# A change to a kernel

A Trainium2 kernel in Tile. Each change is traced through the code before it is run; then its result is given, and at the end why.

## The inputs

From the reference program:

~~~python
D_MODEL = 2048
BATCH = 1
SEQ = 256
DEPTH = 2
N_META = 16
BLOCK = 128
FRONT_PAD = (-N_META) % BLOCK
N_A_LAYERS = DEPTH // 2
N_B_LAYERS = DEPTH - N_A_LAYERS
RWKV_HEAD = 64
RWKV_HEADS = D_MODEL // RWKV_HEAD
LORA_DECAY = 96
LORA_ICLR = 96
LORA_VRES = 64
LORA_GATE = 256
SB_HEAD = 128
SB_HEADS = D_MODEL // SB_HEAD
D_FF = -(-8 * D_MODEL // (3 * 256)) * 256
RMS_EPS = 1e-6
GN_EPS = 64e-5
kernel_name = 'hybrid_rwkv7_stickbreaking_yoco'
_drawn_inputs = setup_inputs
def setup_inputs(seed: int = 0) -> dict:
    key = jax.random.key(seed)
    ks = iter(jax.random.split(key, 48))
    f32 = jnp.float32
    def nrm(shape, scale):
        return jax.random.normal(next(ks), shape, f32) * scale
    def unif(shape, lo, hi):
        return jax.random.uniform(next(ks), shape, f32, lo, hi)
    D, F, NA, NB = D_MODEL, D_FF, N_A_LAYERS, N_B_LAYERS
    d_in = D ** -0.5
    d_out = D ** -0.5 * (2 * DEPTH) ** -0.5
    return {
        'x': nrm((BATCH, SEQ, D), 1.0),
        'meta_tokens': nrm((N_META, D), 1.0),
        'mix_norm_g': 1.0 + nrm((DEPTH, D), 0.02),
        'ffn_norm_g': 1.0 + nrm((DEPTH, D), 0.02),
        'ffn_w_gate': nrm((DEPTH, D, F), d_in),
        'ffn_w_up': nrm((DEPTH, D, F), d_in),
        'ffn_w_down': nrm((DEPTH, F, D), F ** -0.5 * (2 * DEPTH) ** -0.5),
        'rwkv_mu': unif((NA, 6, D), 0.0, 1.0),
        'rwkv_w_r': nrm((NA, D, D), d_in),
        'rwkv_w_k': nrm((NA, D, D), d_in),
        'rwkv_w_v': nrm((NA, D, D), d_in),
        'rwkv_w_o': nrm((NA, D, D), d_out),
        'rwkv_dec_w0': unif((NA, D), -6.0, -1.0),
        'rwkv_dec_w1': nrm((NA, D, LORA_DECAY), d_in),
        'rwkv_dec_w2': nrm((NA, LORA_DECAY, D), 0.1 * LORA_DECAY ** -0.5),
        'rwkv_a_w0': nrm((NA, D), 0.1),
        'rwkv_a_w1': nrm((NA, D, LORA_ICLR), d_in),
        'rwkv_a_w2': nrm((NA, LORA_ICLR, D), 0.1 * LORA_ICLR ** -0.5),
        'rwkv_g_w1': nrm((NA, D, LORA_GATE), d_in),
        'rwkv_g_w2': nrm((NA, LORA_GATE, D), LORA_GATE ** -0.5),
        'rwkv_k_k': 0.85 + nrm((NA, D), 0.02),
        'rwkv_k_a': 1.0 + nrm((NA, D), 0.02),
        'rwkv_r_k': nrm((NA, RWKV_HEADS, RWKV_HEAD), 0.1),
        'rwkv_gn_w': 1.0 + nrm((NA, D), 0.02),
        'rwkv_gn_b': nrm((NA, D), 0.02),
        'rwkv_v_w0': 1.0 + nrm((NA - 1, D), 0.1),
        'rwkv_v_w1': nrm((NA - 1, D, LORA_VRES), d_in),
        'rwkv_v_w2': nrm((NA - 1, LORA_VRES, D), 0.1 * LORA_VRES ** -0.5),
        'kv_norm_g': 1.0 + nrm((D,), 0.02),
        'sb_w_k': nrm((D, D), d_in),
        'sb_w_v': nrm((D, D), d_in),
        'sb_k_gain': 1.0 + nrm((SB_HEAD,), 0.02),
        'sb_w_q': nrm((NB, D, D), d_in),
        'sb_q_gain': 1.0 + nrm((NB, SB_HEAD), 0.02),
        'sb_w_o': nrm((NB, D, D), d_out),
    }
def setup_inputs(seed=0):
    import zlib
    import numpy as np
    out = dict(_drawn_inputs(seed))
    spreads = {}
    factors = {'mix_norm_g': 5.106,
     'ffn_norm_g': 40.744,
     'rwkv_dec_w1': 64.0,
     'rwkv_dec_w2': 64.0,
     'rwkv_a_w0': 4.422,
     'rwkv_a_w1': 4.77,
     'rwkv_a_w2': 4.758,
     'rwkv_k_k': 200.0,
     'rwkv_k_a': 8.0,
     'rwkv_gn_w': 200.0,
     'rwkv_gn_b': 200.0,
     'kv_norm_g': 200.0,
     'sb_k_gain': 200.0,
     'sb_q_gain': 200.0,
     'rwkv_dec_w0': 3.689}
    for name, (base, spread) in spreads.items():
        noise = np.random.default_rng([zlib.crc32(name.encode()), seed]).standard_normal(out[name].shape)
        drawn = base * np.exp(spread * noise) if base else spread * noise
        out[name] = jnp.asarray(drawn.astype(out[name].dtype))
    for name, factor in factors.items():
        out[name] = (out[name] * factor).astype(out[name].dtype)
    return out
~~~

## The kernel

This version passes the check below. Parts that the changes do not touch are left out, as marked.

~~~python
import math
from contextlib import ExitStack, nullcontext
import numpy as np
import concourse.bacc as bacc
import concourse.bass as bass
import concourse.tile as tile
from concourse import mybir
from concourse.bass_utils import run_bass_kernel_spmd
F32 = mybir.dt.float32
F32R = mybir.dt.float32r
AF = mybir.ActivationFunctionType
ALU = mybir.AluOpType
PSUM = bass.MemoryType.PSUM
D = 2048
NK = D // 128
META = 16
SEQ = 256
T = META + SEQ
F = 5632
NQ = 4
FB = F // 128 // NQ
HD = 64
C = 64
NCH = 4
RMS_EPS = 1e-6
GN_EPS = 64e-5
DEC_C = -math.exp(-0.5)
VEC = ["mu0", "mu1", "mu2", "mu3", "mu4", "mu5", "dec_w0", "a_w0", "k_k", "k_a", "r_k",
       "gn_w", "gn_b", "g_mix0", "g_ffn0", "g_kv", "g_mix1", "g_ffn1"]
NV = len(VEC) * NK + 2
CONST = {}
ALIAS = {"kk": "ld"}
NRAW = 4
NWHL = 6
G0 = 4
NWX = 10
NSQ = 3
RSTEP = 4
NXL = 7
LEAD = 4
DRAIN = {13: 18 / 32, 14: 27 / 32, 15: 1.0}
# ... lines 42 to 48 stand in the diff
NTAIL = 2
NWARM = 8
KHEAD = 13
KPOOL = 6
ASTRIDE = 2
ASTEP = 4
BUFS = {n: 2 for n in "BK AR0 G An Tt X AK BV0".split()}
BUFS.update(ARV=3, bv=3, pe=4)
def _consts():
    cols = []
    pos = 0
    def put(name, a):
        nonlocal pos
        a = np.asarray(a, np.float32).reshape(128, -1)
        CONST[name] = (pos, a.shape[1])
        cols.append(a)
        pos += a.shape[1]
    p = np.arange(128)
    i64 = np.arange(64)
    blk = (p[:, None] // 64 == p[None, :] // 64).astype(np.float32)
    put("ident", np.eye(128))
    put("cen", np.eye(128) - blk / 64)
    put("blk", blk)
    put("blk64", blk / 64)
    pi = p[:, None] % 64
    eye64 = (pi == i64[None, :])
    put("eye64", eye64)
    strict = pi < i64[None, :]
    incl = pi <= i64[None, :]
    put("mask2", np.concatenate([incl, strict], 1))
    i16 = np.arange(META)
    m0 = np.zeros((128, 3, META))
    for h in (0, 64):
        for r in (0, 32):
            m0[h + r:h + r + META, 0:2] = (i16[:, None] < i16[None, :])[:, None]
            m0[h + r:h + r + META, 2] = i16[:, None] <= i16[None, :]
# ... lines 85 to 95 left out
    reset[META::C] = 0
# ... lines 97 to 102 left out
    q = np.arange(SEQ) + META
    a0 = p[:, None] < q[None, :]
    a1 = (128 + p[:, None]) < q[None, 112:]
    k2 = 144 + p[:, None]
    a2 = (k2 >= 256) & (k2 < q[None, 240:])
# ... lines 108 to 112 left out
class Turns:
    def __init__(self, pools):
        self.pools, self.n = pools, 0
    def tile(self, *args, **kw):
        self.n ^= 1
        kw["tag"] = "b"
        return self.pools[1 - self.n].tile(*args, **kw)
class Builder:
# ... lines 121 to 130 left out
    def cst(self, name):
        o, n = CONST[name]
        t = self.consts
        if o >= NC1:
            t, o = self.consts2, o - NC1
        return t[:, o:o + n]
# ... lines 137 to 144 left out
    def parts(self, src, nk, m):
        nc = self.nc
        step = max(1, 512 // m)
        for j0 in range(0, nk, 2 * step):
# ... lines 149 to 151 left out
            for k0 in range(j0, j1, step):
                k1 = min(j1, k0 + step)
                n = (k1 - k0) * m
                self.turn[2] ^= 1
                if self.wx and self.turn[2]:
# ... lines 157 to 160 left out
                part = raw[:, (k0 - j0) * m:(k1 - j0) * m]
                nc.scalar.copy(hi, part)
                nc.vector.tensor_tensor(lo, part, hi.bitcast(F32), ALU.subtract)
                yield [(hi[:, k * m:(k + 1) * m], lo[:, k * m:(k + 1) * m]) for k in range(k1 - k0)]
    def mmbank(self):
        self.turn[0] ^= 1
        pool, tag = (self.pfr, "fr") if self.wide and self.turn[0] else (self.pmm, "mm")
        return pool.tile([128, 512], F32, name="mm", tag=tag)
    def scbank(self, name):
        self.turn[1] ^= 1
        pool, tag = (self.psd, "sd") if self.turn[1] else (self.psc, "sc")
        return pool.tile([128, 512], F32, name=name, tag=tag)
    def mm3k(self, out, w, x, first, last):
        mm = self.nc.tensor.matmul
        if len(x) == 2:
            mm(out, w[0], x[0], start=first, stop=False)
            mm(out, w[0], x[1], start=False, stop=False)
            return mm(out, w[1], x[0], start=False, stop=last)
        n = x[0].shape[1]
        mm(out[:, :n], w[1], x[0], start=first, stop=False, skip_group_check=True)
        return mm(out, w[0], x[2], start=False, stop=last, skip_group_check=True)
    def scaled(self, dst, out, rs):
        V, n = self.nc.vector, dst.shape[1]
# ... lines 184 to 187 left out
        self.nc.scalar.copy(c, out[:, n:])
        V.tensor_tensor(dst, out[:, :n], c, ALU.add)
        V.tensor_tensor(dst, dst, rs, ALU.mult)
    def added(self, h, out):
        n = h.shape[1]
        for c in range(0, out.shape[1], n):
            self.nc.vector.tensor_tensor(h, h, out[:, c:c + n], ALU.add)
    def whl_pair(self, part):
# ... lines 196 to 199 left out
        self.cast = nc.scalar.copy(hi, part)
# ... lines 201 to 208 left out
    def proj_pair(self, srcs, acts):
        parts = [self.parts(src, NK, 128) for src in srcs]
        out = [self.mmbank()[:, :acts[0][-1].shape[1]] for _ in srcs]
        k = 0
        for ws in zip(*parts):
            for i in range(len(ws[0])):
                for o, w in zip(out, ws):
# ... lines 216 to 231 left out
    def split(self, src, pool, engine=None):
        nc = self.nc
        x = self.pair_tile(pool, src.shape[1])
        nc.scalar.copy(x[0], src)
        self.low_part = (engine or nc.vector).tensor_tensor(x[1], src, x[0].bitcast(F32), ALU.subtract)
        return x
    def split_gain(self, src, g, pool):
        nc = self.nc
        x = self.pair_tile(pool, src.shape[1])
        nc.scalar.activation(x[0], src, AF.Copy, scale=g)
        nc.vector.scalar_tensor_tensor(x[1], src, g, x[0].bitcast(F32), ALU.mult, ALU.subtract)
        return x
    def build(self):
        tc, nc = self.tc, self.nc
        with ExitStack() as ctx:
# ... lines 247 to 254 left out
            for n in ("pmm", "pfr", "psc", "psd"):
# ... lines 256 to 258 left out
                self.bank.update({f"{n}{i}": x for i, x in enumerate(two)})
            self.wide = False
            self.turn = [0, 0, 0]
# ... lines 262 to 267 left out
            with ExitStack() as c2:
# ... lines 269 to 274 left out
                self.kr = c2.enter_context(tc.tile_pool(name="kr", bufs=NK))
# ... lines 276 to 285 left out
                self.ffn(1, META)
    def load_tokens(self):
        nc = self.nc
        nc.scalar.dma_start(self.vecs, self.a["vecs"])
        self.hn = [self.xs2.tile([128, T + 1], F32, name="hn", tag="s") for _ in range(NK)]
        self.x2 = [self.xs1.tile([128, 2 * T], F32, name="xx", tag="hl") for _ in range(NK // 2)]
# ... lines 292 to 295 left out
    def vectors(self):
# ... lines 297 to 308 left out
        self.one = self.dv[:, b + 2:b + 3]
# ... lines 310 to 315 left out
        nc.vector.tensor_scalar(self.dv[:, 2 * NK:3 * NK], v16("k_a"), -1.0, 2.0,
                                ALU.mult, ALU.add)
# ... lines 318 to 320 left out
        nc.vector.tensor_scalar(self.dv[:, 3 * NK:9 * NK], self.vecs[:, 0:6 * NK], -1.0, 1.0,
                                ALU.mult, ALU.add)
# ... lines 323 to 328 left out
    def time_mix(self):
# ... lines 330 to 344 left out
        with ExitStack() as ctx:
            sp = ctx.enter_context(tc.tile_pool(name="sp", bufs=1, reuse_waits="tile"))
            self.dq = nc.sync
            self.static = []
            self.s2 = []
            zero = sp.tile([128, 2, 2, 2, 64], F32, name="zero", tag="X", bufs=BUFS["X"])
            zero = zero.rearrange("p a b c t -> p (a b c t)")[:, :325]
            nc.gpsimd.memset(zero, 0.0)
            for i in range(2):
                st = {}
                for n, w in (("V0", 64),):
                    st[n] = sp.tile([128, w], F32, name=f"{n}_{i}", tag=f"{n}_{i}")
# ... lines 357 to 363 left out
            for t, n in zip(self.blk, ("blk", "blk64")):
                nc.scalar.copy(t, self.cst(n))
# ... lines 366 to 368 left out
            with tc.manual_schedule(engines={mybir.EngineType.PE, mybir.EngineType.SP}):
# ... lines 370 to 373 left out
    def prologue(self, hid):
        tc, nc, a = self.tc, self.nc, self.a
        V, A = nc.vector, nc.scalar
        with ExitStack() as ctx:
# ... lines 378 to 389 left out
            for _ in range(NWARM):
                nc.tensor.matmul(warm[:, :128], od, od, start=True, stop=True)
            for k in range(0, NK, 2):
# ... lines 393 to 395 left out
                V.tensor_tensor(s2, sq[:, :T], sq[:, T:], ALU.add)
                nc.tensor.matmul(ss[:, :T], od, s2, start=k == 0, stop=k == NK - 2)
            for _ in range(NWARM):
# ... lines 399 to 403 left out
            A.activation(r, r, AF.Exp, scale=-0.5)
            V.tensor_tensor(rn, r, r, ALU.mult)
            V.scalar_tensor_tensor(rn, ms, RMS_EPS, rn, ALU.add, ALU.mult)
            V.scalar_tensor_tensor(rn, rn, -3.0, r, ALU.add, ALU.mult)
            def mixed(i, k, out):
                u = pt.tile([128, T], F32, name="u", tag="u", bufs=NSQ)
                A.mul(u, hn[k][:, :T], self.vec(f"mu{i}", k))
                V.scalar_tensor_tensor(out, hn[k][:, 1:], self.vec(f"om{i}", k), u, ALU.mult, ALU.add)
            def mix(i, k, pool):
# ... lines 413 to 417 left out
                A.copy(hi, x)
# ... lines 419 to 447 left out
            A.copy(sel, self.cst("sel"))
            kq = [self.psc.tile([128, 512], F32, name="kq", tag="sc") for _ in range(2)]
            self.k = []
            self.rkd = self.dram.tile([32, T], F32, name="rkd", tag="rkd", bufs=1)
            def key_out(m, ps):
                kt = self.kp.tile([128, T], F32, name="kt", tag="kp")
                A.copy(kt, ps)
# ... lines 455 to 458 left out
                A.activation(s2, kt, AF.Square, scale=self.vec("k_k", m))
                if m < NK - 1:
                    hs = pt.tile([128, 2 * T], F32R, name="hs", tag="hs", bufs=1)
                    A.copy(hs[:, :T], s2)
# ... lines 463 to 472 left out
            def head_sq(m, s2):
                o = 14 - 2 * (m % 8)
                out = kq[m // 8][:, :T]
                if m == NK - 1:
                    nc.tensor.matmul(out[:32], self.cst("sel")[:, o:o + 32], s2, start=False,
# ... lines 478 to 487 left out
            def key_norm(i, t):
# ... lines 489 to 491 left out
                A.activation(rk, rk, AF.Exp, scale=-0.5)
# ... lines 493 to 500 left out
            def hsplit(t, name):
# ... lines 502 to 504 left out
                A.copy(hi, t)
                V.tensor_tensor(lo, t, hi.bitcast(F32), ALU.subtract)
                return hi, lo
            def rest():
# ... lines 509 to 535 left out
                for i, name in ((1, "dec_w1"), (4, "a_w1")):
# ... lines 537 to 540 left out
                    else:
                        A.copy(t, bk[i, 0][:96, :T])
                        self.ha = hsplit(t, name)
                for j in range(2):
                    g = xtile()
                    A.activation(g, bk[5, j][:, :T], AF.Tanh, scale=0.5)
                    V.tensor_scalar(g, g, 0.5, 0.5, ALU.mult, ALU.add)
# ... lines 548 to 553 left out
            for m in range(G0, NK):
                key_out(m, self.proj(a["w_k"][m], xk))
                for _ in range(RSTEP):
# ... lines 557 to 575 left out
    def rstd_of(self, ms):
# ... lines 577 to 581 left out
        nc.scalar.activation(r[:, :n], r[:, :n], AF.Exp, scale=-0.5)
        self.newton(r[:, :n], ms, RMS_EPS, t[:, :n])
        return r[:, :n]
    def newton(self, r, x, eps, t):
        V = self.nc.vector
        V.tensor_tensor(t, r, r, ALU.mult)
        V.scalar_tensor_tensor(t, x, eps, t, ALU.add, ALU.mult)
        V.tensor_scalar(t, t, -0.5, 1.5, ALU.mult, ALU.add)
        V.tensor_tensor(r, r, t, ALU.mult)
    def scan(self, sp):
        self.sp = sp
        self.turn[1] = 0
        self.rot = (self.pfr, "fr"), (self.psc, "sc"), (self.psd, "sd")
        self.steady = False
# ... lines 596 to 609 left out
        self.latest = self.outputs = None
        self.load_low(None, pairs[0])
        for n in range(-3, NK):
            get = lambda i: pairs.get(n + i)
            A, M, B, C = get(0), get(1), get(2), get(3)
            if n == -1:
                fill(10)
            f = fill if C else lambda k: fill(k * DRAIN[n])
            self.steady = 0 <= n <= JOINED
            if self.steady:
                self.period(n, A, M, B, C, get(4), f)
                continue
            if n == NK - 1:
                self.rot = self.rot[-1:]
            if M:
                M.inverse(n != -1)
            if A or C:
                self.split_low(A, C)
# ... lines 628 to 656 left out
            if C:
                C.lora()
            if B:
                (f if C else fill)(1)
                B.bonus()
# ... lines 662 to 665 left out
            if B and n + 2 == NK - 1:
                self.rot = self.rot[1:]
# ... lines 668 to 699 left out
            if M:
                if B and A:
                    self.turn[1] += 1
# ... lines 703 to 712 left out
    def period(self, n, A, M, B, C, D, f):
        M.inverse()
        self.split_low(A, C)
# ... lines 716 to 720 left out
        marks.append(B.mark)
        B.scores(1)
        if n > 0:
            A.apply()
            marks.append(A.mark)
        B.chunk0(A.cb)
# ... lines 727 to 732 left out
        marks.append(A.mark)
        self.moved = self.last
        self.split_low_rest(A, C)
        A.states()
        A.step(1)
        if n > 0:
            M.left(16)
            marks.append(M.mark)
# ... lines 741 to 754 left out
        B.bonus()
        A.squares = A.parts(A.sq)
        C.lora()
# ... lines 758 to 775 left out
        for x in C.received:
# ... lines 777 to 781 left out
        A.gate("k0")
# ... lines 783 to 786 left out
    def load_low(self, A, C):
        if not (A or C):
# ... lines 789 to 791 left out
        if C:
            p = C.p
            nc.sync.dma_start(self.low[:, :256], a["lora2"][p][:, :256])
            C.rn = C.t272("rn")
            nc.sync.dma_start(C.rn, self.rkd[2 * p:2 * p + 2].unsqueeze(1).to_broadcast([2, 64, T]))
        if A:
            nc.sync.dma_start(self.low[:, 256:], a["lora2"][A.p][:, 256:512])
    def split_low(self, A, C):
        c = slice(0 if C else 256, 512 if A else 256)
        h = self.l2.tile([128, 512], F32R, name="w2h", tag="w2h", bufs=1)
        l = self.l2.tile([128, 512], F32R, name="w2l", tag="w2l", bufs=1)
        hi = self.nc.scalar.copy(h[:, c], self.low[:, c])
        nosync = mybir.DependencyInfo(mybir.DependencyClass.NoSync, mybir.DependencyReason.DATA)
        self.low_parts = h, l, c, nosync
        if not self.steady:
            self.split_low_rest(A, C)
        if self.latest and not (self.steady and A.p):
            self.tc.add_manual_dep(hi.ins, self.latest.ins.name, nosync,
                                   reason="weights that land late")
    def split_low_rest(self, A, C):
        h, l, c, nosync = self.low_parts
        lo = self.nc.vector.tensor_tensor(l[:, c], self.low[:, c], h[:, c].bitcast(F32), ALU.subtract)
        if self.steady:
            self.tc.add_manual_dep(lo.ins, self.moved.ins.name, nosync,
                                   reason="behind the transition products")
        for x, o, r in (C, 0, 96), (A, 256, 128):
            if x:
                x.w2 = [(h[:r, i:i + 128], l[:r, i:i + 128]) for i in (o, o + 128)]
    def behind(self, later, earlier):
        if earlier:
            self.tc.add_manual_dep(later.ins, earlier.ins.name, mybir.DependencyInfo(
                mybir.DependencyClass.NoSync, mybir.DependencyReason.DATA), reason="order")
    def rbank(self, name, after=None):
        if self.steady:
            return self.bank[PLAN[name]].tile([128, 512], F32, name=name, tag="b")
        if after is None or self.outputs is None:
            self.turn[1] += 1
        else:
# ... lines 830 to 835 stand in the diff
        raws = []
        def load():
            if len(raws) < len(todo):
                src, j0, j1 = todo[len(raws)]
                raw = self.wraw.tile([128, (j1 - j0) * 128], F32, name="raw", tag="raw")
                if isinstance(src, list):
                    for i, x in enumerate(src):
                        nc.sync.dma_start(raw[:, i * 128:i * 128 + 128], x)
                else:
                    nc.sync.dma_start(raw, src[:, j0 * 128:j1 * 128])
                raws.append(raw)
        nosync = mybir.DependencyInfo(mybir.DependencyClass.NoSync, mybir.DependencyReason.DATA)
        count = [0]
        self.steps = []
        def split(raw, k0, k1):
            hi, lo = self.whl_pair(raw[:, k0 * 128:k1 * 128])
            count[0] += 1
            if 12 < count[0] <= 30:
                self.tc.add_manual_dep(self.cast.ins, self.steps[4 * (count[0] - 4) + 3].ins.name,
                                       nosync, reason="splits in step with their use")
            elif self.steady and count[0] % 8 in (7, 0, 1):
                self.tc.add_manual_dep(self.rest.ins, self.moved.ins.name, nosync,
                                       reason="splits for later behind the transition products")
            return [(hi[:, k * 128:(k + 1) * 128], lo[:, k * 128:(k + 1) * 128])
                    for k in range(k1 - k0)]
        for _ in range(NRAW):
            load()
        yield None
        ahead = None
        for i, (src, j0, j1) in enumerate(todo):
# ... lines 866 to 912 left out
    def finish_h(self, k, n0, first, gains):
# ... lines 914 to 920 left out
        else:
            nc.vector.tensor_tensor(self.sqacc[:, n0:], self.sqacc[:, n0:], sq[:, n0:], ALU.add)
        return [self.split_gain(h[:, m0:], self.vec(g, k), pool) for g, m0, pool in gains]
    def norm_rstd(self, n0):
        nc = self.nc
        ms = self.scbank("ms")
        nc.tensor.matmul(ms[:, :T - n0], self.cst("onesD"), self.sqacc[:, n0:], start=True, stop=True)
        return self.rstd_of(ms[:, :T - n0])
    def wo_first(self):
# ... lines 930 to 950 left out
        self.turn[0] = 1
        for m in range(nh + 1, NK):
            self.wo.append(self.proj(a["w_o"][m], self.o, late=m == nh + 1))
            for k in range(len(acts), min(m + 1, len(acts) + 2) if m < NK - 1 else NK):
                h = self.h[k]
                nc.vector.tensor_tensor(h, h, self.wo[k], ALU.add)
# ... lines 957 to 960 left out
    def ffn(self, layer, n0):
        nc, a = self.nc, self.a
        n = T - n0
        gains = [("g_kv", 0, self.xs1), ("g_mix1", META, self.xs2)] if layer == 0 else None
# ... lines 965 to 998 left out
    def head_norm(self, x, n, gain, out):
# ... lines 1000 to 1003 left out
        nc.scalar.copy(hs[:, :n], sq[:, :n])
# ... lines 1005 to 1011 left out
        nc.scalar.activation(y[:, :n], y[:, :n], AF.Exp, scale=-0.5)
        t = self.at.tile([128, T], F32, name="ht", tag="ht")
        nc.scalar.activation(t[:, :n], y[:, :n], AF.Square)
        nc.vector.scalar_tensor_tensor(t[:, :n], ms[:, :n], RMS_EPS, t[:, :n], ALU.add, ALU.mult)
        nc.vector.tensor_scalar(t[:, :n], t[:, :n], -0.5, 1.5, ALU.mult, ALU.add)
        nc.vector.scalar_tensor_tensor(y[:, :n], y[:, :n], gain, t[:, :n], ALU.mult, ALU.mult)
        nc.vector.tensor_tensor(out, x, y[:, :n], ALU.mult)
    def attention(self):
        tc, nc, a = self.tc, self.nc, self.a
        rs = self.rs
        with ExitStack() as ctx:
            self.pre = tc.keep_in_program_order(
                nc.scalar.preload_act_table_set("natural_log_exp_and_others"))
            self.at = at = ctx.enter_context(tc.tile_pool(name="at", bufs=2))
            self.ones = at.tile([128, 128], F32R, name="ones", tag="ones", bufs=1)
            nc.scalar.copy(self.ones, self.cst("ones128"))
            self.tri, self.one128, self.ident = (
                at.tile([128, 128], F32R, name=s + "r", tag=s + "r", bufs=1) for s in ("tri", "ones", "ident"))
            for t, s in ((self.tri, "tri"), (self.one128, "ones"), (self.ident, "ident")):
                nc.scalar.copy(t, self.cst(s))
            self.barred = at.tile([128, 416], F32R, name="barred", tag="barred", bufs=1)
            nc.vector.tensor_scalar(self.barred, self.cst("nmask"), -30000.0, -30000.0, ALU.mult, ALU.add)
            Ks, Vs = [], []
            xs = []
            def key_norm(m):
                kv = self.kr.tile([128, 2 * T], F32, name="kv", tag="hl")
                k = kv[:, :T]
                Vs.append(kv[:, T:])
# ... lines 1040 to 1060 left out
            for m in range(NK):
                ps = self.proj(a["sb_w_o"][m], os)
                h = self.h[m]
                self.added(h[:, META:], ps)
                self.dump("h3", m, h[:, META:])
                acts.append(self.finish_h(m, META, m == 0, [("g_ffn1", META, self.xs2)])[0])
            self.hx = acts
            self.rs = self.norm_rstd(META)
    def attn_head(self, m, K, Vv, rs, os):
        nc, a, at = self.nc, self.a, self.at
        PE, V, A = nc.tensor, nc.vector, nc.scalar
        ps = yield from self.proj_steps(a["sb_w_q"][m], self.hx3, ASTEP)
        x = at.tile([128, T], F32, name="qx", tag="kx", bufs=3)
        self.scaled(x[:, :SEQ], ps, rs[:, META:])
# ... lines 1075 to 1078 left out
        for i, o in enumerate((0, 128, 144)):
            PE.transpose(tb[:, i * 128:i * 128 + 128], Vv[:, o:o + 128], self.cst("ident"))
        vt = at.tile([128, 384], F32, name="vt", tag="vt")
        A.copy(vt, tb[:, :384])
# ... lines 1083 to 1086 left out
        for c0, c1, q0, k0 in parts:
            PE.matmul(z[:, c0:c1], K[:, k0:k0 + 128], q[:, q0:], start=True, stop=True)
# ... lines 1089 to 1091 left out
        A.activation(e, e, AF.Exp, scale=-1.0)
        A.activation(e, e, AF.Ln, bias=self.one)
        lk = at.tile([128, n], F32, name="lk", tag="lk")
        lkh, lkl = (at.tile([128, n], F32R, name=s, tag=s) for s in ("lkh", "lkl"))
        V.scalar_tensor_tensor(lk, z[:, :n], 0.0, e, ALU.max, ALU.add)
        V.tensor_tensor(lk, lk, self.cst("nmask"), ALU.mult)
        A.copy(lkh, lk)
        V.tensor_tensor(lkl, lk, lkh.bitcast(F32), ALU.subtract)
        V.scalar_tensor_tensor(e, z[:, :n], 0.0, e, ALU.min, ALU.subtract)
        yield 1
        lt = self.psd.tile([128, 512], F32, name="lt", tag="sd")
        two = lt[:, 112:400].rearrange("p (a t) -> p a t", a=2)[:, :, 128:144]
        PE.matmul(lt[:, :n], self.ident, self.barred, start=True, stop=False)
        for lk in (lkh, lkl):
            PE.matmul(lt[:, :n], self.tri, lk, start=False, stop=False)
            PE.matmul(lt[:, 112:256], self.one128, lk[:, 256:400], start=False, stop=False)
            PE.matmul(two, self.one128, lk[:, 400:416].unsqueeze(1).to_broadcast([128, 2, 16]),
                      start=False, stop=lk is lkl)
        yield 1
        V.tensor_tensor(e, e, lt[:, :n], ALU.add)
        A.activation(e, e, AF.Exp)
        yield 1
        op = self.psd.tile([128, 512], F32, name="op", tag="sd")
        PE.matmul(op[:, :SEQ], vt[:, 0:128], e[:, 0:256], start=True, stop=False)
        PE.matmul(op[:, 112:SEQ], vt[:, 128:256], e[:, 256:400], start=False, stop=False)
        PE.matmul(op[:, 240:SEQ], vt[:, 256:384], e[:, 400:416], start=False, stop=True)
        yield 1
        o = at.tile([128, SEQ], F32, name="o", tag="o")
        A.copy(o, op[:, :SEQ])
# ... lines 1121 to 1126 stand in the diff
        self.b, self.p, self.nc = b, p, b.nc
        self.V, self.A, self.PE = b.nc.vector, b.nc.scalar, b.nc.tensor
    def t272(self, name, n=T):
        tag = ALIAS.get(name, name)
        return self.b.sp.tile([128, n], F32, name=name, tag=tag, bufs=BUFS.get(tag, 1))
    def big(self, name, *shape):
        return self.b.sp.tile([128, *shape], F32, name=name, tag=name, bufs=BUFS.get(name, 1))
    def vec(self, name):
        return self.b.vec(name, self.p)
    def head_sums(self, name, block, x, after=None):
        out = self.b.rbank(name, after)[:, :T]
        for i in range(2):
            self.PE.matmul(out, block, x[:, i * T:i * T + T], start=i == 0, stop=i == 1)
        return out
    def parts(self, x):
        hs = self.b.sp.tile([128, 2 * T], F32R, name="hs", tag="hs")
        self.A.copy(hs[:, :T], x)
        self.rest = self.V.tensor_tensor(hs[:, T:], x, hs[:, :T].bitcast(F32), ALU.subtract)
        return hs
    def lora(self):
        b, p, V, A, nc = self.b, self.p, self.V, self.A, self.nc
        kt = b.k[p]
        wd, wa = self.w2
        rn = self.rn
        zw = b.rbank("zw", 1)
        b.mm3k(zw[:, :T], wd, b.hw, True, True)
        za = b.rbank("za", 0)
        b.mm3k(za[:, :T], wa, b.ha, True, True)
        L = self.t272("L")
        ld = self.t272("ld")
        A.activation(ld, zw[:, :T], AF.Tanh, bias=self.vec("hdw0"), scale=0.5)
        V.tensor_scalar(ld, ld, 0.5 * DEC_C, 0.5 * DEC_C, ALU.mult, ALU.add)
        V.tensor_tensor_scan(L, b.cst("reset"), ld, 0.0, ALU.mult, ALU.add)
        ta = self.t272("ta")
        A.activation(ta, za[:, :T], AF.Tanh, bias=self.vec("ha0"), scale=0.5)
        self.P = P = b.P
        self.Pc = Pc = P[:, 17:].rearrange("p (c t) -> p c t", t=65)
        A.activation(P[:, 1:17], L[:, :META], AF.Exp)
        A.activation(Pc[:, :, 1:], L[:, META:].rearrange("p (c t) -> p c t", t=C), AF.Exp)
        self.pe = pe = self.big("pe", 4)
        A.activation(pe, L[:, META - 1:META + 3 * C:C], AF.Exp)
        Q = self.t272("Q")
        A.activation(Q, L, AF.Exp, scale=-1.0, bias=b.lhalf)
        self.k2 = k2 = self.t272("k2")
        V.tensor_scalar(k2, ta, self.vec("k_a"), self.vec("oka"), ALU.mult, ALU.add)
        V.tensor_tensor(k2, k2, kt, ALU.mult)
        kk = self.t272("kk")
        V.scalar_tensor_tensor(kk, kt, self.vec("k_k"), rn, ALU.mult, ALU.mult)
        b.dump("kk", p, kk)
        b.dump("k2", p, k2)
        self.ARV = ARV = self.big("ARV", 3, 4, 64)
        self.BK = BK = self.big("BK", 4, 2, 64)
        st = b.static[p % 2]
        self.V0 = st["V0"]
        self.pad = pad = b.ring[:, 3072 + p % 2 * 768:3328 + p % 2 * 768]
        self.SC0, self.B0 = pad[:, 0:144], pad[:, 144:208]
        self.AR0 = AR0 = pad[:, 208:256].rearrange("p (s t) -> p s t", t=META)
        def c4(ap):
            return ap[:, META:].rearrange("p (q r t) -> p q r t", q=2, r=2)
        def par(tile, first, second):
            f = tile.rearrange("p (q r) s t -> p q (r s) t", q=2)
            return f[:, :, first:second + 3:2 + second - first]
        V.scalar_tensor_tensor(AR0[:, 0:2], kk[:, :META].unsqueeze(1).to_broadcast([128, 2, META]),
                               -1.0, P[:, :META].unsqueeze(1).to_broadcast([128, 2, META]),
                               ALU.mult, ALU.mult)
        V.scalar_tensor_tensor(ARV[:, 1], kk[:, META:].rearrange("p (c t) -> p c t", t=C), -1.0,
# ... lines 1193 to 1207 stand in the diff
        r = V.tensor_tensor(self.ARV[:, 0], rp[:, META:].rearrange("p (c t) -> p c t", t=C),
                            self.Pc[:, :, 1:], ALU.mult)
        self.rk = self.t272("rs")
        rk = V.scalar_tensor_tensor(self.rk, rp, self.vec("hrk"), self.k2, ALU.mult, ALU.mult)
        self.rk = self.parts(self.rk)
# ... lines 1213 to 1230 stand in the diff
                             z0[:, 0:48].rearrange("p (s t) -> p s t", s=3),
                             cst("m_c0").rearrange("p (s t) -> p s t", s=3), ALU.mult)
        if not self.b.steady:
            self.BV0 = self.big("BV0", 128)
            self.A.copy(self.BV0, z0[:, 256:384])
    def scores(self, i, between=None):
        b, p = self.b, self.p
        if i == 0:
            self.sb = [b.rbank("ba"), b.rbank("bb")]
        for c, h in ORDER[4 * i:4 * i + 4]:
            u = (c - 1) * 128
            for s in range(2):
                self.mark = self.PE.matmul(self.sb[h][HS[s], u:u + 128], self.BK[HS[h], c - 1, s],
                               self.ARV[HS[h], 0:2, c - 1],
                               start=True, stop=True)
        if i == 0:
            return
        g0, g1 = p % 2, 2 + p % 3
        self.G0, self.G1 = b.G[:, g0], b.G[:, g1]
        self.G01 = b.G[:, g0:g1 + 1:g1 - g0]
        o1, o2 = g1 * 512, 2560 + p % 2 * 768
        five = b.ring[:, o2:o2 + 640].rearrange("p (a r t) -> p a r t", a=5, r=2)
        self.five = five
        self.G2 = five[:, :4].rearrange("p (h q) r t -> p h q r t", h=2)
        m2 = b.cst("mask2").rearrange("p (s t) -> p s t", s=2).unsqueeze(1).to_broadcast([128, 4, 2, 64])
        for h in range(2):
            self.V.tensor_tensor(b.twice(o1 + h * 256, o2 + h * 256),
                                 self.sb[h].rearrange("p (x s t) -> p x s t", x=4, s=2), m2, ALU.mult)
        if not b.steady:
            self.blocks16(between)
    def blocks16(self, between=None):
# ... lines 1262 to 1268 stand in the diff
        b.dq.dma_start(self.As, self.diag(s1))
    @staticmethod
    def diag(t):
        f = t.rearrange("s i t -> (s i t)").rearrange("(n x) -> n x", x=16 * 65)
        return f[:, 0:1024].rearrange("n (i t) -> n i t", t=64)[:, :, 0:16]
    def neg(self):
        b = self.b
        b0 = [b.rbank("b00"), b.rbank("b01")]
# ... lines 1277 to 1283 stand in the diff
        for h in range(2):
# ... lines 1285 to 1298 stand in the diff
        b, V, As = self.b, self.nc.gpsimd, self.As
        Tm = b.sp.tile([40, 64], F32, name="Tm", tag="Tm")
        for i in range(1, 15):
            n = 15 - i
            t = Tm[:, :i * n].rearrange("p (i t) -> p i t", t=n)
            V.tensor_tensor(t, As[:, 0:i, i:i + 1].to_broadcast([40, i, n]),
                            As[:, i:i + 1, i + 1:].to_broadcast([40, i, n]), ALU.mult)
            V.tensor_tensor(As[:, 0:i, i + 1:], As[:, 0:i, i + 1:], t, ALU.add)
            if i == 1:
                V.memset(As.rearrange("p i t -> p (i t)")[:, ::17], 1.0)
    def inverse(self, fetched=True):
        b = self.b
        self.s2 = b.s2[self.p % 2]
        b.dq.dma_start(self.diag(self.s2), self.As)
        if fetched:
            self.fetch()
    def fetch(self):
        b = self.b
        self.Tt = self.big("Tt", 5, 64)
        for r in range(2):
            b.dq.dma_start(self.Tt[HS[r]], self.s2.rearrange("(a r) i t -> r i a t", r=2)[r, 0:64])
    def turned(self):
        b = self.b
        self.tb = tb = b.rbank("tb", 2)
        for r in range(2):
            for q in range(2):
                u = (r * 2 + q) * 128
                self.PE.transpose(tb[:, u:u + 128], self.BK[:, q * 2 + r].rearrange("p s t -> p (s t)"),
                                  b.cst("ident"))
    def tokens(self, after=None):
        b, PE, A = self.b, self.PE, self.A
        if not b.steady:
            self.turned()
        tb = self.tb
        tv = b.rbank("tv", 1)
        for q in range(2):
            PE.transpose(tv[:, q * 128:q * 128 + 128], self.ARV[:, 1, q * 2:q * 2 + 2].rearrange("p c t -> p (c t)"), b.cst("ident"))
        for q in range(2):
            PE.matmul(tv[:, 256 + q * 128:384 + q * 128], self.ARV[:, 2, q * 2:q * 2 + 2].rearrange("p c t -> p (c t)"), b.cst("cen"),
                      start=True, stop=True)
        for r in range(2):
            with b.tc.issue_after(after.ins) if after else nullcontext():
                A.copy(self.G0[:, :, :, r],
                       tb[:, r * 256:r * 256 + 256].rearrange("p (q h t) -> p h q t", q=2, h=2))
        self.AK = self.big("AK", 2, 2, 2, 64)
# ... lines 1344 to 1350 stand in the diff
        k0 = b.rbank("k0")
        for h in range(2):
# ... lines 1353 to 1362 stand in the diff
    def left(self, s):
        b, V, PE = self.b, self.V, self.PE
        Tt, An = self.Tt, self.An
        flat = "p c t -> p (c t)"
        self.Tn = self.big("Tn", 4, 64)
        with b.tc.issue_after(b.last.ins):
            V.transpose(self.Tn.rearrange(flat), Tt[:, :4].rearrange(flat))
        yb = b.rbank(f"yb{s}")
# ... lines 1371 to 1388 stand in the diff
            for r in HS:
                self.PE.matmul(zb[r, i * 64:i * 64 + 64], self.Tn[r, i], self.Ys[r, i], start=True, stop=True)
        self.b.filled = self.V.tensor_tensor(self.Tt[:, :4], self.Tt[:, :4],
                             zb[:, :256].rearrange("p (c t) -> p c t", t=64), ALU.add)
    def apply(self):
        b, X = self.b, self.X
        wa = b.rbank("wa")
# ... lines 1396 to 1402 stand in the diff
        self.Ah = self.big("Ah", 4, 64)
# ... lines 1404 to 1410 stand in the diff
        self.Mp = self.big("Mp", 4, 64)
# ... lines 1412 to 1419 stand in the diff
                            b.cst("eye64").unsqueeze(1).to_broadcast([128, 2, 64]), ALU.add)
            b.last = V.tensor_tensor(self.Rh.rearrange("p (q r) t -> p q r t", q=2)[:, :, r], x[:, :, 1],
                            self.ARV[:, 0].rearrange("p (q r) t -> p q r t", q=2)[:, :, r], ALU.add)
    def half(self, kind, c, i):
        o = META + (c - 1) * C if kind == "y" else T + (c - 1) * 64
        return self.cb[HS[i], o:o + 64]
# ... lines 1426 to 1433 stand in the diff
            q, r = (c - 1) // 2, (c - 1) % 2
            for kind in "sy" if c < 4 else "y":
                for i in range(2):
                    x = self.X[:, r, q, i]
                    w = (self.G0[:, i, q, r], x) if kind == "s" else (x, self.G1[:, i, q, r])
                    PE.matmul(self.half(kind, c, i), *w, start=False, stop=False, skip_group_check=True)
    def step(self, c):
        A, S = self.A, self.S
        for kind in "sy" if c < 4 else "y":
            for i, h in enumerate(HS):
                w = (self.Mp[h, c - 1], S[h, c]) if kind == "s" else (S[h, c], self.Rh[h, c - 1])
                self.PE.matmul(self.half(kind, c, i), *w, start=False, stop=True, skip_group_check=True)
        if c < 4:
            self.copied = A.activation(S[:, c + 1], self.cb[:, T + (c - 1) * 64:T + c * 64],
                                       AF.Copy, scale=self.pe[:, c:c + 1])
            return
        self.y = self.t272("y")
        A.copy(self.y, self.cb[:, :T])
        self.sq = self.t272("sq")
        A.activation(self.sq, self.y, AF.Square)
        self.b.dump("y", self.p, self.y)
    def norm(self):
        self.deviation()
        self.normed()
    def deviation(self):
        A = self.A
        vb = self.head_sums("vb", self.b.blk[1], self.squares)
        self.vb, self.rs2 = vb, rs2 = vb, self.t272("rs2")
        A.activation(rs2, vb, AF.Ln, bias=self.b.gneps)
        A.activation(rs2, rs2, AF.Exp, scale=-0.5)
    def normed(self, after=None):
        V, y, sq, vb, rs2 = self.V, self.y, self.sq, self.vb, self.rs2
        self.b.behind(V.tensor_tensor(sq, rs2, rs2, ALU.mult), after)
        V.scalar_tensor_tensor(sq, vb, GN_EPS, sq, ALU.add, ALU.mult)
        V.scalar_tensor_tensor(rs2, sq, -3.0, rs2, ALU.add, ALU.mult)
        V.tensor_tensor(y, y, rs2, ALU.mult)
        V.scalar_tensor_tensor(y, y, self.vec("mgn"), self.bv, ALU.mult, ALU.add)
    def gate(self, bank="gp"):
        b = self.b
        w = self.w2
        self.gp = gp = b.rbank(bank)
        b.mm3k(gp[:, :T], w[0], b.hg[0], True, False)
        b.mm3k(gp[:, :T], w[1], b.hg[1], False, True)
    def gated(self, after=None):
        b = self.b
        o = b.kp.tile([128, T], F32, name="o", tag="kp")
        b.behind(self.V.scalar_tensor_tensor(o, self.y, self.vec("gn_b"), self.gp[:, :T], ALU.add, ALU.mult),
# ... lines 1481 to 1530 left out
~~~

## The check

Each version is built for the chip and then run in the instruction-level simulator with its race detector on. The run must end, and the outputs must be finite and agree with the reference within bounds. A version can fail by a data race, a semaphore race, a deadlock, NaN or inf, wrong values, a read of memory that it has not written, or a refusal by the build. The simulator fills memory that was never written with NaN and refuses most reads of bytes that still belong to an earlier tile. Tile gives a tile its slot at its first write; tiles of one tag take their slots in the order in which the code first writes them, while other ready work may be reordered; a deadlock over slots is found when the kernel is built.

## Change 1, to the kernel above

~~~diff
--- before.py
+++ after.py
@@ -42,7 +42,7 @@
 PSTEP = 8
 JOINED = NK - 4
 PLAN = {name: bank for bank, names in {
-    "pfr0": "zb32 b00 bonus", "pfr1": "wa yb16 zw kv", "psc0": "ba rm1 zb16 za",
+    "pfr0": "zb32 b00 w16 bonus w32", "pfr1": "wa yb16 zw kv", "psc0": "ba rm1 zb16 za",
     "psc1": "bb rm0 tv vb gp", "psd0": "cb yb32", "psd1": "b01 tb k0"}.items()
     for name in names.split()}
 NHEAD = 4
@@ -830,6 +830,11 @@
             self.turn[1] = self.outputs + after
         pool, tag = self.rot[self.turn[1] % len(self.rot)]
         return pool.tile([128, 512], F32, name=name, tag=tag)
+    def corner(self, s):
+        if self.steady:
+            return self.rbank(f"w{s}")
+        turns = self.rot[self.turn[1] % len(self.rot)][0]
+        return turns.pools[turns.n].tile([128, 512], F32, name="w", tag="b")
     def chunks(self, jobs):
         nc = self.nc
         todo = [(src, j, min(j + 8, n)) for src, n in jobs for j in range(0, n, 8)]
@@ -1121,6 +1126,7 @@
         self.dump("ao", m, o)
         os[m] = self.split(o, self.xs1)
 HS = (slice(0, 64), slice(64, 128))
+PAIRS = HS, HS[::-1]
 ORDER = [(c, (c + i) % 2) for i in (1, 0) for c in range(1, 5)]
 class Pair:
     def __init__(self, b, p):
@@ -1193,15 +1199,13 @@
                                Pc[:, :, :C], ALU.mult, ALU.mult)
         V.scalar_tensor_tensor(kk, ta, 1.0, kk, ALU.add, ALU.mult)
         V.tensor_tensor(self.B0[:, 0:META], kk[:, :META], Q[:, :META], ALU.mult)
-        V.tensor_tensor(par(BK, 0, 1), c4(kk), c4(Q), ALU.mult)
+        V.tensor_tensor(par(BK, 1, 0), c4(kk), c4(Q), ALU.mult)
         V.tensor_tensor(self.B0[:, 32:32 + META], k2[:, :META], Q[:, :META], ALU.mult)
-        V.tensor_tensor(par(BK, 1, 0), c4(k2), c4(Q), ALU.mult)
+        V.tensor_tensor(par(BK, 0, 1), c4(k2), c4(Q), ALU.mult)
     def after_v(self, vp):
         A = self.A
         A.copy(self.V0[:, 32:32 + META], vp[:, :META])
-        A.copy(self.swapped(), vp[:, META:].rearrange("p (q r t) -> p q r t", q=2, r=2))
-    def swapped(self):
-        return self.ARV[:, 2].rearrange("p (q r) t -> p q r t", q=2)[:, :, ::-1]
+        A.copy(self.ARV[:, 2], vp[:, META:].rearrange("p (c t) -> p c t", t=C))
     def after_r(self, rp):
         V = self.V
         V.tensor_tensor(self.AR0[:, 2], rp[:, :META], self.P[:, 1:17], ALU.mult)
@@ -1213,18 +1217,18 @@
         self.received = r, rk, self.rest
     def chunk0(self, cb=None):
         z0 = cb[:, T + 192:T + 240] if self.b.steady else self.b.rbank("z0")
-        for h in HS:
-            self.PE.matmul(z0[h, 0:48], self.B0[h], self.AR0[h].rearrange("p s t -> p (s t)"),
+        for h, o in PAIRS:
+            self.PE.matmul(z0[o, 0:48], self.B0[h], self.AR0[h].rearrange("p s t -> p (s t)"),
                            start=not self.b.steady, stop=True, skip_group_check=True)
         self.z0 = z0
         if not self.b.steady:
             self.chunk0_tokens((z0, z0))
     def chunk0_tokens(self, z0):
         PE, cst = self.PE, self.b.cst
-        for z, h in zip(z0, HS):
-            PE.matmul(z[h, 256:320], self.B0[h], cst("eye64")[h], start=True, stop=True)
-        for z, h in zip(z0, HS):
-            PE.matmul(z[h, 320:384], self.V0[h], cst("cen")[h, h], start=True, stop=True)
+        for z, (h, o) in zip(z0, PAIRS):
+            PE.matmul(z[o, 256:320], self.B0[h], cst("eye64")[h], start=True, stop=True)
+        for z, (h, o) in zip(z0, PAIRS):
+            PE.matmul(z[o, 320:384], self.V0[h], cst("cen")[h, h], start=True, stop=True)
     def chunk0_out(self):
         cst, z0 = self.b.cst, self.z0
         self.V.tensor_tensor(self.pad[:, :192].rearrange("p (s x) -> p s x", s=3)[:, :, 0:META],
@@ -1262,7 +1266,7 @@
         b = self.b
         s1 = b.dram.tile([10, 65, 64], F32, name="s1", tag="s1")
         for r in range(2):
-            b.dq.dma_start(s1.rearrange("(a r) i t -> r i a t", r=2)[r, 0:64], self.five[HS[r], :, r])
+            b.dq.dma_start(s1.rearrange("(a r) i t -> r i a t", r=2)[r, 0:64], self.five[HS[1 - r], :, r])
         if between:
             between()
         self.As = b.sp.tile([40, 16, 16], F32, name="As", tag="As")
@@ -1277,7 +1281,7 @@
         for c, h in ORDER:
             q, r = (c - 1) // 2, (c - 1) % 2
             self.PE.matmul(b0[h][HS[r], q * 64:(q + 1) * 64], self.ARV[HS[h], 1, c - 1],
-                           self.BK[HS[h], c - 1, r], start=True, stop=True)
+                           self.BK[HS[h], c - 1, 1 - r], start=True, stop=True)
         self.An = An = self.big("An", 4, 64)
         if b.steady:
             self.chunk0_tokens(b0)
@@ -1285,14 +1289,14 @@
             self.A.copy(An[:, h * 2:h * 2 + 2].rearrange("p c t -> p (c t)"), b0[h][:, :128])
         if b.steady:
             self.BV0 = self.big("BV0", 128)
-            for h, r in enumerate(HS):
-                self.A.copy(self.BV0[r], b0[h][r, 256:384])
+            for h, (_, o) in enumerate(PAIRS):
+                self.A.copy(self.BV0[o], b0[h][o, 256:384])
     def bonus(self):
         bp = self.head_sums("bonus", self.b.blk[0], self.rk, 0)
         self.bv = self.t272("bv")
         self.V.tensor_tensor(self.bv[:, :META], self.V0[:, 32:32 + META], bp[:, :META], ALU.mult)
-        c4 = lambda x: x[:, META:].rearrange("p (q r t) -> p q r t", q=2, r=2)
-        self.b.last = self.V.tensor_tensor(c4(self.bv), self.swapped(), c4(bp), ALU.mult)
+        c4 = lambda x: x[:, META:].rearrange("p (c t) -> p c t", t=C)
+        self.b.last = self.V.tensor_tensor(c4(self.bv), self.ARV[:, 2], c4(bp), ALU.mult)
     def solve(self):
         if self.b.steady:
             self.blocks16()
@@ -1344,7 +1348,7 @@
         A.copy(self.AK[:, :, 0], tv[:, :256].rearrange("p (q h t) -> p q h t", q=2, h=2))
         self.X = X = self.big("X", 2, 2, 2, 64)
         for r in range(2):
-            A.copy(X[HS[1 - r], r], tv[HS[1 - r], 256:].rearrange("p (q h t) -> p q h t", q=2, h=2))
+            A.copy(X[HS[r], r], tv[HS[r], 256:].rearrange("p (q h t) -> p q h t", q=2, h=2))
     def values(self):
         b, PE, A, X = self.b, self.PE, self.A, self.X
         kv = b.rbank("kv")
@@ -1353,10 +1357,10 @@
             for c in range(1, 5):
                 q, r = (c - 1) // 2, (c - 1) % 2
                 PE.matmul(kv[HS[r], (h * 2 + q) * 64:(h * 2 + q + 1) * 64],
-                          self.G2[HS[1 - r], h, q, r], X[HS[1 - r], r, q, h],
+                          self.G2[HS[r], h, q, r], X[HS[r], r, q, h],
                           start=True, stop=True)
-        for h in HS:
-            PE.matmul(k0[h, 0:64], self.SC0[h, 0:64], self.BV0[h, 64:128], start=True, stop=True)
+        for h, o in PAIRS:
+            PE.matmul(k0[h, 0:64], self.SC0[o, 0:64], self.BV0[o, 64:128], start=True, stop=True)
         A.copy(self.AK[:, :, 1], kv[:, 0:256].rearrange("p (h q t) -> p q h t", q=2, h=2))
         self.KV0 = self.big("KV0", 64)
         A.copy(self.KV0, k0[:, 0:64])
@@ -1371,18 +1375,21 @@
         for i in range(4):
             for r in HS:
                 PE.matmul(yb[r, i * 64:i * 64 + 64], An[r, i], Tt[r, i], start=True, stop=True)
-        for h in HS:
-            w = (Tt[h, 4], self.KV0[h]) if s == 16 else (self.BV0[h, 0:64], self.WV0[h])
-            self.mark = PE.matmul(yb[h, 256:320], *w, start=True, stop=True)
+        wb = b.corner(s)
+        for h, o in PAIRS:
+            if s == 16:
+                self.mark = PE.matmul(wb[o, 256:320], Tt[h, 4], self.KV0[h], start=True, stop=True)
+            else:
+                self.mark = PE.matmul(wb[h, 256:320], self.BV0[o, 0:64], self.WV0[o], start=True, stop=True)
         self.Ys = self.big("Ys", 4, 64)
         V.tensor_tensor(self.Ys, yb[:, :256].rearrange("p (c t) -> p c t", t=64),
                         b.cst(f"lv{s}").unsqueeze(1).to_broadcast([128, 4, 64]), ALU.mult)
         if s == 16:
             self.WV0 = self.big("WV0", 64)
-            V.tensor_tensor(self.WV0, yb[:, 256:320], self.BV0[:, 64:128], ALU.add)
+            V.tensor_tensor(self.WV0, wb[:, 256:320], self.BV0[:, 64:128], ALU.add)
         else:
             self.S = self.big("S", 5, 64)
-            self.A.activation(self.S[:, 1], yb[:, 256:320], AF.Copy, scale=self.pe[:, 0:1])
+            self.A.activation(self.S[:, 1], wb[:, 256:320], AF.Copy, scale=self.pe[:, 0:1])
     def right(self, s):
         zb = self.b.rbank(f"zb{s}")
         for i in range(4):
@@ -1396,7 +1403,7 @@
         for h in range(2):
             for c in range(1, 5):
                 q, r = (c - 1) // 2, (c - 1) % 2
-                self.mark = self.PE.matmul(wa[HS[r], (h * 2 + q) * 128:(h * 2 + q + 1) * 128],
+                self.mark = self.PE.matmul(wa[HS[1 - r], (h * 2 + q) * 128:(h * 2 + q + 1) * 128],
                                self.Tt[HS[r], h * 2 + q], self.AK[HS[r], q, :, h],
                                start=True, stop=True)
         wa4 = wa.rearrange("p (h q s t) -> p q h s t", q=2, h=2, s=2)
@@ -1404,7 +1411,7 @@
         copy = self.A.copy if b.steady else self.V.tensor_copy
         copy(self.Ah, wa.rearrange("p (a s t) -> p a s t", a=4, s=2)[:, :, 0])
         for r in range(2):
-            b.latest = self.A.copy(X[HS[r], r], wa4[HS[r], :, :, 1])
+            b.latest = self.A.copy(X[HS[1 - r], r], wa4[HS[1 - r], :, :, 1])
     def trans(self):
         b, V = self.b, self.V
         self.Rh = self.big("Rh", 4, 64)
@@ -1412,8 +1419,8 @@
         rm = [b.rbank("rm0"), b.rbank("rm1")]
         for c, h in [(1, 0), (2, 1), (3, 0), (4, 1), (1, 1), (2, 0), (3, 1), (4, 0)]:
             q, r = (c - 1) // 2, (c - 1) % 2
-            self.mark = self.PE.matmul(rm[r][HS[h], q * 128:q * 128 + 128], self.Ah[HS[r], h * 2 + q],
-                           self.G01[HS[r], :, h, q, r], start=True, stop=True)
+            self.mark = self.PE.matmul(rm[r][HS[h], q * 128:q * 128 + 128], self.Ah[HS[1 - r], h * 2 + q],
+                           self.G01[HS[1 - r], :, h, q, r], start=True, stop=True)
         for r in range(2):
             x = rm[r][:, :256].rearrange("p (q s t) -> p q s t", q=2, s=2)
             V.tensor_tensor(self.Mp.rearrange("p (q r) t -> p q r t", q=2)[:, :, r], x[:, :, 0],
@@ -1426,8 +1433,8 @@
     def start(self):
         self.cb = cb = self.b.rbank("cb")
         self.b.outputs = self.b.turn[1]
-        for h in HS:
-            self.PE.matmul(cb[h, 0:META], self.WV0[h], self.SC0[h, 128:128 + META], start=True, stop=True)
+        for h, o in PAIRS:
+            self.PE.matmul(cb[h, 0:META], self.WV0[o], self.SC0[o, 128:128 + META], start=True, stop=True)
     def states(self):
         PE = self.PE
         for c in range(1, 5):
~~~

### Trace

1. The hunks in order.
- `PLAN`: adds `w16` and `w32` to bank `pfr0`.
- `corner(s)`: new; steady gives `rbank(f"w{s}")`, otherwise a `"b"` tile from `turns.pools[turns.n]`.
- `PAIRS`: pairs (h, o) = (0:64, 64:128), (64:128, 0:64).
- `lora`: swaps the `BK` slots of `kk` and `k2`.
- `after_v`, `bonus`: `ARV[:, 2]` is no longer swapped.
- `chunk0`, `chunk0_tokens`, `neg` (`BV0`): outputs move to half `o`.
- `blocks16`: reads `five[HS[1 - r], :, r]`.
- `neg`: moving operand is `BK[..., 1 - r]`.
- `tokens`: V half of `X` goes to `HS[r]`.
- `values`: `kv` reads `HS[r]`; `k0` reads half `o`.
- `left`: the chunk-0 product moves from `yb` to `wb`, with crossed halves.
- `apply`: output at `HS[1 - r]`, copy into `X[HS[1 - r], r]`.
- `trans`, `start`: operands read from the other half.

2. `PAIRS`. `PAIRS = HS, HS[::-1]` is ((H0, H1), (H1, H0)); `for h, o in PAIRS` gives h=H0, o=H1, then h=H1, o=H0. `h` is the head's half and `o` the opposite one.

3. `BK` layout. `par(BK, 0, 1)` slices `0:4:3`, indices 0 and 3 of (r s): (r0,s0), (r1,s1), so s=r. `par(BK, 1, 0)` slices `1:3:1`: s=1-r. Now B (from `kk`) sits at s=1-r and K at s=r. All four slots are still written. `neg` reads `BK[HS[h], c - 1, 1 - r]`, which is B.

4. `scores`. The product for slot s lands on partitions `HS[s]`, so B rows lie on `HS[1-r]` and K rows on `HS[r]`. For c=1 (r=0): K on H0, B on H1; c=2 reverses; c=3 and c=4 repeat. `blocks16` takes `five[HS[1 - r], :, r]`, the B rows. `values` takes `G2[HS[r], h, q, r]`, the K rows. `mask2` uses `p % 64`, so either half is masked alike.

5. V placement. `tokens` multiplies `ARV[:, 2, q*2:q*2+2]` as stationary operand; its (c t) columns become output partitions. Unswapped, chunk (q, r) lands on `HS[r]`. `X[HS[r], r]` is copied from `tv[HS[r], 256:]` and read by `values` on the same half as its `G2` partner. `bonus` multiplies natural-order `ARV[:, 2]` by natural-order `bp`, both [128, 4, 64].

6. Chain to `states`. `An`, `Tt`, `AK` stay on `HS[r]` (`s1` keeps index r, `fetch` is unchanged). `apply` writes `wa[HS[1 - r]]`: r=0 fills H1 and r=1 fills H0 for each of four 128-column blocks, so `wa` is whole. U goes to `X[HS[1 - r], r]`, the half V does not hold. `turned` transposes `BK` with (s t) as partitions, so `G0[..., r]` has B on `HS[1-r]`, K on `HS[r]`; `G1` has the same from step 4. `states` contracts over 128 partitions: B meets U, K meets V. `trans` reads `Ah[HS[1 - r]]` and `G01[HS[1 - r], :, h, q, r]`, the B rows of chunk parity r. Consistent.

7. Chunk 0 values. Head h's scores land on `z0[o]`, so `SC0` holds head h on half o; `BV0` likewise. The DMA `five[HS[1 - r], 4, r]` gives entry r of the fifth pair from partitions `HS[1-r]`, which hold head r; `fetch` puts it at `Tt[HS[r], 4]`, head r on its own half. `five[:, 4]` is ring columns o2+512 to o2+640, equal to `pad[:, 0:128]` (3072 = 2560+512); `chunk0_out` writes all three slabs on all 128 partitions. `k0[h]` = `SC0[o]` with `BV0[o]`, tokens on h. `left(16)`: `Tt[h, 4]`, `KV0[h]` into `wb[o]`, added to `BV0[:, 64:128]` on o. `left(32)`: `BV0[o]`, `WV0[o]` into `wb[h]`, the state on h. `start` contracts on o into `cb[h]`. Every pair shares its start partition.

8. Row tiles in one bank. The Trainium skill, page "PSUM — Partial Sum Buffer", states that column tiles may share a bank on disjoint partitions, that different row tiles may not, and that such writes into one bank × quadrant raised a collision when measured. The crossing makes this the main question, bank by bank.
- `wb`: row H0 to partitions H1, row H1 to H0, disjoint quadrants. In `yb` they would have met the `An`/`Tt` writes (row r to r) from the other row tile; the move to `wb` removes that.
- `k0`: only the two crossed writes, disjoint quadrants.
- `kv`: row r to partitions r throughout.
- `wa`: row r to 1-r throughout.
- `rm[r]`: one row tile, `HS[1-r]`, per bank.
- `b0[h]`: `neg` uses row h; steady `chunk0_tokens(b0)` pairs `b0[0]` with row H0, `b0[1]` with row H1. One row tile per bank.
- Non-steady `z0`: all three groups go row h to o.

9. `cb` in steady. `chunk0(A.cb)` writes row h to partitions o at columns 464 to 512; `start` writes row o to partitions h. For quadrants of H0: `start` uses row H1, `chunk0` (o=H0) uses row H1. Same row tile. `step` writes row h to h, the other row tile. Between them stand `A.states()` with full 128-row matmuls, and `step(1)` reads `S[h, 1]`, `Mp`. In `period` `chunk0` precedes `states` and `step(1)`; the position of `start` is in left-out lines, but `states` has `start=False` and needs it earlier. `start` clears the bits per bank × quadrant and both halves are still covered, so `chunk0` with `start=False` overwrites on cleared bits provided it follows `start`, an order the diff does not alter. Whether full-height matmuls separate the two row tiles in time, the Trainium skill does not say directly; it states MATMULs start and end in program order, with tiles in distinct row groups overlapping ("TensorE: Matmul & The Clock Gate"), and full-height ones overlap both groups.

10. Steady slots of `pfr0`. The tiles rotate `zb32, b00, w16, bonus, w32`. `w16` is freed by the `WV0` add, which needs `BV0` of the same pair, written a period earlier by `neg`. `bonus` follows `M.left(16)` in the printed `period`. `b00` is freed by ScalarE copies into `An` and `BV0` (two buffers each) of pair B; those wait on releases from an earlier pair. `w32` is freed by the `S[:, 1]` activation, and `zb32` follows it in `right(32)`. The positions of `neg` and `left(32)` are left out; no printed line makes a release wait on a later tile.

11. Non-steady `corner`. `Turns.tile` flips `n` then uses `pools[1 - n]`, so after allocating `yb` the entry `pools[turns.n]` is the other bank. `wb` does not flip `n`, so the next tile of that `Turns` takes the same bank after `wb`, whose reader follows immediately in code. Does the other bank hold a tile read later, such as `cb`? At n=15 `self.rot[-1:]` leaves only `psd`, but M is absent, and which `left` calls run there is in left-out lines. At n=13 `rot[1:]` leaves `psc`, `psd`. The previous occupant of that bank cannot be named from the printed lines; a long-lived `cb` there would give a slot cycle. This stays open.

12. Weighing. Every value path in steps 3 to 7 closes, and no read of unwritten bytes appears. No certain fault was found. Possible faults, in order: a slot deadlock at build from `corner` outside the steady periods, then a bank conflict on `cb` between crossed and straight row tiles. The riskiest new access is the `wb` tile of `corner`, closed as far as printed by `turns.pools[turns.n]`, which selects the bank `yb` does not use. The forecast is a pass.

Verdict before the run: it passes the check (chance of passing: 66 in 100).

### Result

The version failed with a data race.

~~~text
PsumBankConflict: PSUM bank conflict (core 0): PE WRITE(cb_9010) and the earlier PE WRITE(cb_9010) both use PSUM bank 7, partitions 0-31, and nothing orders them: the earlier instruction is PE instruction #4400 and engine PE is only synchronized with PE instructions through #4399. PSUM collision: two Tensor Engine matmuls from different row tiles (stationary operands at SBUF partitions 64 and 0, tiling mode 64x64) write the same PSUM bank quadrant (partitions 0-63 and 0-63) without ordering. The PE array runs different row tiles of one tiling mode concurrently; on trn2 this is NRT error 1004 (PSUM_COLLISION) at 4 or more fp32 columns per matmul and silently wrong sums at 1-2 columns.
Prior Instruction I-9011 :  PE Matmult wait:S[DVE_49]>=1015 out=[dt.float32@cb_9010_set:[[512, 64], [1, 16]]] in=[dt.float32@G_2052_set+266112:[[4096, 64], [1, 16]], dt.float32@WV0_8636_set+4096:[[64, 64], [1, 64]]] start_tensor_calc=True stop_tensor_calc=True tile_size=(64, 64) tile_position=(64, 0) 
Current Instruction I-9027 :  PE Matmult out=[dt.float32@cb_9010_set+272:[[512, 64], [1, 64]]] in=[dt.float32@S_8818_set+64:[[320, 64], [1, 64]], dt.float32@Mp_8978_set:[[256, 64], [1, 64]]] start_tensor_calc=False stop_tensor_calc=True tile_size=(64, 64) tile_position=(0, 0) 
~~~

## Trying a fix

Step 9 found it: I-9011 is `start` for h=H0, tile_position (64, 0); I-9027, byte offset 272, is `step(1)`, tile (0, 0). The 14 `states` matmuls between them order nothing for the checker. Steady `chunk0` crosses `cb` likewise. Crossing only `k0` and `left(16)` keeps both straight.

~~~diff
--- before.py
+++ after.py
@@ -1218,6 +1218,6 @@
     def chunk0(self, cb=None):
         z0 = cb[:, T + 192:T + 240] if self.b.steady else self.b.rbank("z0")
-        for h, o in PAIRS:
-            self.PE.matmul(z0[o, 0:48], self.B0[h], self.AR0[h].rearrange("p s t -> p (s t)"),
+        for h in HS:
+            self.PE.matmul(z0[h, 0:48], self.B0[h], self.AR0[h].rearrange("p s t -> p (s t)"),
                            start=not self.b.steady, stop=True, skip_group_check=True)
         self.z0 = z0
@@ -1226,8 +1226,8 @@
     def chunk0_tokens(self, z0):
         PE, cst = self.PE, self.b.cst
-        for z, (h, o) in zip(z0, PAIRS):
-            PE.matmul(z[o, 256:320], self.B0[h], cst("eye64")[h], start=True, stop=True)
-        for z, (h, o) in zip(z0, PAIRS):
-            PE.matmul(z[o, 320:384], self.V0[h], cst("cen")[h, h], start=True, stop=True)
+        for z, h in zip(z0, HS):
+            PE.matmul(z[h, 256:320], self.B0[h], cst("eye64")[h], start=True, stop=True)
+        for z, h in zip(z0, HS):
+            PE.matmul(z[h, 320:384], self.V0[h], cst("cen")[h, h], start=True, stop=True)
     def chunk0_out(self):
         cst, z0 = self.b.cst, self.z0
@@ -1290,6 +1290,6 @@
         if b.steady:
             self.BV0 = self.big("BV0", 128)
-            for h, (_, o) in enumerate(PAIRS):
-                self.A.copy(self.BV0[o], b0[h][o, 256:384])
+            for h, r in enumerate(HS):
+                self.A.copy(self.BV0[r], b0[h][r, 256:384])
     def bonus(self):
         bp = self.head_sums("bonus", self.b.blk[0], self.rk, 0)
@@ -1361,5 +1361,5 @@
                           start=True, stop=True)
         for h, o in PAIRS:
-            PE.matmul(k0[h, 0:64], self.SC0[o, 0:64], self.BV0[o, 64:128], start=True, stop=True)
+            PE.matmul(k0[o, 0:64], self.SC0[h, 0:64], self.BV0[h, 64:128], start=True, stop=True)
         A.copy(self.AK[:, :, 1], kv[:, 0:256].rearrange("p (h q t) -> p q h t", q=2, h=2))
         self.KV0 = self.big("KV0", 64)
@@ -1381,5 +1381,5 @@
                 self.mark = PE.matmul(wb[o, 256:320], Tt[h, 4], self.KV0[h], start=True, stop=True)
             else:
-                self.mark = PE.matmul(wb[h, 256:320], self.BV0[o, 0:64], self.WV0[o], start=True, stop=True)
+                self.mark = PE.matmul(wb[h, 256:320], self.BV0[h, 0:64], self.WV0[h], start=True, stop=True)
         self.Ys = self.big("Ys", 4, 64)
         V.tensor_tensor(self.Ys, yb[:, :256].rearrange("p (c t) -> p c t", t=64),
@@ -1434,6 +1434,6 @@
         self.cb = cb = self.b.rbank("cb")
         self.b.outputs = self.b.turn[1]
-        for h, o in PAIRS:
-            self.PE.matmul(cb[h, 0:META], self.WV0[o], self.SC0[o, 128:128 + META], start=True, stop=True)
+        for h in HS:
+            self.PE.matmul(cb[h, 0:META], self.WV0[h], self.SC0[h, 128:128 + META], start=True, stop=True)
     def states(self):
         PE = self.PE
~~~

All 64-row writes into `cb` now go straight, half to the same half. The DMA puts head 1-r at `Tt[HS[r], 4]`; crossed `k0` puts the same head's `KV0` there, and `left(16)` returns it to its own half, so values close. `k0` and `wb` keep crossed writes in tiles of their own. The tile count is unchanged and the build passed, so slots look safe; a later bank conflict hidden so far is the remaining risk. A pass is likely. Chance of passing: 83 in 100.

The patched version passed the check.

The pass confirms that straight `start` and `chunk0` writes satisfy the checker and that the chunk-0 values still agree; it was not run on a chip, and no hunk was tested alone. The patch cures the fault. The 272 that the section above calls a byte offset counts fp32 elements: it is `T`, where `half("s", 1, 0)` starts. The patch gives up the change's crossing in `chunk0`, `BV0`, `left(32)` and `start`. "Crossing only `k0` and `left(16)`" holds for chunk 0; `apply` still crosses into `wa`. `left(32)` could write `yb` again without `w32`.

## Why change 1 failed

The rule, from the message and the Trainium skill ("PSUM — Partial Sum Buffer"), which agree: two row tiles of one tiling mode that write one bank × quadrant need synchronization, disjoint columns included. Before the change, `start`, `chunk0` and `step` all went from row h to partitions h. Whether the full-height matmuls in between prevent the overlap on a chip was not tested.

The trace in hindsight. Step 9 found the pair: "`step` writes row h to h, the other row tile." It then leaned on "Between them stand `A.states()` with full 128-row matmuls, and `step(1)` reads `S[h, 1]`, `Mp`". Program order on PE is not the synchronization that the rule asks for, and no printed line makes `step(1)` wait on `start`: its operands `Mp` and `S[h, 1]` are not produced from `cb`. A wait on a PE instruction issued after `start` would also have ordered the two, but the message says that PE is synchronized only through #4399, one before `start`. The step was headed "`cb` in steady"; `cb` outside the steady periods, the likely place of this failure, was not checked for row tiles, and step 11 names it only as a possible slot holder.

Step 12 stopped at "No certain fault was found" and ranked the `corner` deadlock first. That suspicion rested on left-out lines, and no such deadlock arose in the failing or the patched version, which both keep `corner`. The `cb` conflict is visible in `start` and `step`. The value paths and counts of steps 3 to 7 recount correctly.

To carry over. When a change moves a 64-row matmul's operands to the other partition half, list every writer of that PSUM tile with its row tile and output quadrants, in steady and non-steady paths. Two row tiles of one tiling mode that write one bank × quadrant count as a race unless a wait or an explicit drain orders them; matmuls issued in between did not satisfy the checker here.
